# A change to a kernel

A Trainium2 kernel in raw Bass. Each change is traced through the code before it is run; then its result is given, and at the end why.

## The inputs

From the reference program:

~~~python
D_MODEL = 1024
BATCH = 1
SEQ = 512
DEPTH = 1
HEAD_DIM = 128
HEADS_PER_GROUP = 4
ATTN_GROUPS = ((128, 1), (512, 4), (2048, 16))
N_ATTN_GROUPS = len(ATTN_GROUPS)
ATTN_HEADS = HEADS_PER_GROUP * N_ATTN_GROUPS
ATTN_QK_WIDTH = ATTN_HEADS * HEAD_DIM
ATTN_OUT_WIDTH = HEADS_PER_GROUP * HEAD_DIM
BLOCK = 128
ROPE_THETA = 500000.0
ROPE_DIM = HEAD_DIM // 4
SSM_WIDTH = 512
SSM_GROUP = 16
SSM_GROUPS = SSM_WIDTH // SSM_GROUP
SSM_STATE = 64
DT_MIN = 0.001
DT_MAX = 0.1
D_FF = -(-8 * D_MODEL // (3 * 256)) * 256
PLE_DIM = 256
EPS = 1e-6
IN_WIDTH = 3 * ATTN_QK_WIDTH + SSM_WIDTH + 2 * D_MODEL
D_RNN = 1280
RNN_BLOCK = 64
N_RNN_BLOCKS = D_RNN // RNN_BLOCK
CONV_WIDTH = 4
LRU_C = 8.0
N_HEADS_MLA = 16
QK_NOPE = 64
QK_ROPE = 32
V_HEAD = 64
Q_LORA = 384
KV_LORA = 256
ROPE_THETA_2 = 10000.0
Q_BLOCK = 128
D_FF_2 = 2816
FFN_CONV = 3
D_IN = D_RNN + Q_LORA + KV_LORA + QK_ROPE + 2 * D_MODEL
_drawn_inputs = setup_inputs
def setup_inputs(seed=0):
    out = dict(first_inputs(seed))
    for name, value in second_inputs(seed + 1).items():
        if name != "x":
            out[name + "_2"] = value
    return out
def setup_inputs(seed=0):
    import zlib
    import numpy as np
    out = dict(_drawn_inputs(seed))
    spreads = {}
    factors = {'g_mix': 4.196,
     'a_re': 64.0,
     'a_im': 3.316,
     'log_dt': 3.399,
     'b_re': 4.681,
     'b_im': 4.644,
     'c_re': 4.599,
     'c_im': 4.662,
     'b_ada_2': 3.9,
     'norm1_g_2': 8.0,
     'conv_b_2': 7.179,
     'b_gate_a_2': 64.0,
     'b_gate_x_2': 59.294,
     'q_norm_g_2': 8.0,
     'w_uq_2': 2.888,
     'kv_norm_g_2': 8.0,
     'norm2_g_2': 8.0,
     'ffn_conv_b_2': 34.467,
     'final_g_2': 7.57}
    for name, (base, spread) in spreads.items():
        noise = np.random.default_rng([zlib.crc32(name.encode()), seed]).standard_normal(out[name].shape)
        drawn = base * np.exp(spread * noise) if base else spread * noise
        out[name] = __import__('jax').numpy.asarray(drawn.astype(out[name].dtype))
    for name, factor in factors.items():
        out[name] = (out[name] * factor).astype(out[name].dtype)
    return out
~~~

## The kernel

This version passes the check below. Parts that the changes do not touch are left out, as marked.

~~~python
import math
from contextlib import ExitStack
import numpy as np
import concourse.bass as bass
from concourse import mybir
F32 = mybir.dt.float32
F32R = mybir.dt.float32r
BF16 = mybir.dt.bfloat16
I32 = mybir.dt.int32
ALU = mybir.AluOpType
ACT = mybir.ActivationFunctionType
AX = mybir.AxisListType.X
ADD, SUB, MUL, MAX, MIN = ALU.add, ALU.subtract, ALU.mult, ALU.max, ALU.min
T = 512
CB = 8
# ... lines 16 to 25 left out
SMALL = [("g_mix", 8), ("g_ffn", 8), ("g_final", 8), ("n1", 8), ("n2", 8), ("gf2", 8), ("b_ada", 48),
         ("convw", 40), ("convb", 10), ("ba", 10), ("bx", 10), ("lru", 10), ("qg", 3), ("kg", 2),
         ("fcw", 132), ("fcb", 44), ("dskip", 4), ("are", 16), ("aim", 16), ("ldt", 16),
# ... lines 29 to 35 left out
HALF, S_N1, S_N2, S_GF = 94, 32, 40, 48
ST_M, ST_D, ST_1, ST_2, ST_R1, ST_R12, ST_V2, ST_K, ST_Q, ST_N3, ST_F, ST_SP, ST_MM, ST_MD = (
# ... lines 38 to 44 stand in the diff
        "angles": "ang ang1 ang2 rel wts lru_a mod pow bpad masks",
        "residual": "h_out h_fd h_pg h_o2 h_dn x2 fin",
        "gated": "ap ga_ev mg fu_ev pr_ev mg2_ev mg2 ua",
# ... lines 48 to 54 stand in the diff
class Counts:
    def __init__(self, nc, ctx):
        self.nc, self.ctx = nc, ctx
        self.sems, self.total, self.value, self.known = {}, {}, {}, None
# ... lines 59 to 63 left out
    def sig(self, kind, *key, by=1):
        name = SHARED.get(kind, kind)
        n = self.total.get(name, 0) + by
        self.total[name] = n
        if (kind,) + key in self.value:
            raise ValueError(f"{kind} {key} twice")
        self.value[(kind,) + key] = n
        return self.sem(kind), by
    def at(self, kind, *key):
        if self.known is None:
            return self.sem(kind), 1
        return self.sem(kind), self.known[(kind,) + key]
    def start(self):
        self.known, self.value, self.total = self.value, {}, {}
class Dry:
    def op(self, *a, **k):
        return self
    then_inc = wait_ge = matmul = transpose = activation = tensor_tensor = tensor_scalar = op
# ... lines 82 to 87 stand in the diff
YJ = range(22, 26)
Y_OP = [(26 + j, 22 + j) for j in range(4)]
LOW, HIGH, BB, CCP, PP, BL, CP, TT, BT, U4 = 30, 31, 32, 33, 34, (35, 36), 37, 40, (41, 42), 43
ER, EI, RW, DEC, BREP = 44, 45, 46, 47, (75, 76)
GR, GI, W1, W2, W3, H1, H2, Y4 = 48, 49, 50, 26, 27, 28, 29, 27
QT, KT, VT, VN, PT_, PR = (51, 54), (52, 55), (53, 56), (57, 58), (61, 62), (59, 60)
# ... lines 94 to 100 stand in the diff
HS = range(34, 42)
P_RAW, P_OP = (45, 46), [(47, 49), (48, 50)]
# ... lines 103 to 112 left out
QL, KL = [(49, 50), (30, 31), (72, 73)], [(32, 33), (47, 48)]
# ... lines 114 to 131 left out
def program(nc, blocks, wst, xT, pT, small, consts, pos1, pos2, cT, wadaT, bcmp, ccmp, gblk, spare, spare2, us, ys, out):
    ctx = ExitStack()
    with ctx:
# ... lines 135 to 141 left out
        ones = sb("ones", [128, 128])
# ... lines 143 to 155 left out
        B = [ctx.enter_context(nc.psum_tensor(f"bank{i}", [128, 512], F32))[:, :] for i in range(8)]
        counts = Counts(nc, ctx)
        sig, at = counts.sig, counts.at
        def now(kind):
            return counts.sem(kind), counts.total[kind]
        def F(i, n=1):
            return tf[i] if n == 1 else wide[i]
        def R(i):
            return tr[i]
        def col(name, i=0, n=1):
            return sm[:, SOFF[name] + i:SOFF[name] + i + n]
        def half(ap, c):
            return ap[:, 256 * c:256 * c + 256].rearrange("p (i c) -> p i c", i=16)
        first, done = {}, {}
        def made(name, m):
            return at("blk", done[name, m])
# ... lines 172 to 181 left out
        def tensor(e):
# ... lines 183 to 196 left out
            def proj(name, m, bank, ops, ks=None, k0=0, need=None):
                for k in range(len(ops)) if ks is None else ks:
                    if need:
                        e.wait_ge(*at("oplo", need, k))
                    hi, lo = ops[k]
                    blk(name, k0 + k, m, bank, R(hi), R(lo), k == 0, k == len(ops) - 1)
            def proj2(a, ma, ba, b, mb, bb, ops, need, k0=0):
                for k in range(len(ops)):
                    proj(a, ma, ba, ops, [k], k0, need)
                    proj(b, mb, bb, ops, [k], k0)
            def total(name, acc, bank, last=7):
                e.wait_ge(*at("acc", name, last))
                for j in range(4):
                    ins = e.matmul(bank[:, j:j + 1], F(acc)[:, j * 128:(j + 1) * 128], ones[:, 0:1], start=True, stop=True,
                                   skip_group_check=True)
                ins.then_inc(*sig("tot", name))
# ... lines 213 to 217 left out
            def total3(name, tmp, bank):
                e.wait_ge(*at("sq", name, 7))
# ... lines 220 to 223 left out
            def busy(bank, n):
                for _ in range(n):
                    e.matmul(bank[:, 128:256], ones[:, :], ones[:, :], start=True, stop=True)
            def spread(name, dg, bank):
                e.wait_ge(*at("dg", name))
                e.matmul(bank, ones[:, :], F(dg), start=True, stop=True).then_inc(*sig("rb", name))
            def turn(bank, tile, n, kind, *key):
                for c in range(n):
# ... lines 232 to 246 stand in the diff
                return at("gate", s - 36)
            def score(b, part):
                h, g = b // 3, b % 3
                q, k = F(QT[b % 2]), F(KT[b % 2])
                bank = B[2 + part]
                if part == 0:
# ... lines 253 to 268 left out
            def values(b):
                g = b % 3
                e.wait_ge(*at("pt1" if g == 0 else "pt0", b))
                vn, p0, p1 = F(VN[b % 2]), F(PT_[0]), F(PT_[1])
# ... lines 273 to 317 left out
            def rows(kind, g):
                bank = B[2 + g]
                if kind:
                    e.wait_ge(*at("rows_sb", 0, g))
# ... lines 322 to 328 left out
            def share(h):
                if h == 0:
                    e.wait_ge(*at("wts"))
                    e.wait_ge(*at("sel_r"))
                for g in range(3):
                    if h:
                        e.wait_ge(*at("omul", h - 1, g))
                    e.matmul(B[2 + g], R(SELR)[0:64, h * 128:(h + 1) * 128], R(SHARE[g])[0:64, :], start=True, stop=True).then_inc(*sig("bc", h, g))
# ... lines 337 to 348 stand in the diff
                        score(b, 0)
                    if att and part == 1 and b % 3 == 0:
                        score(b, 1)
                    if att and part == 2 and b % 3 == 0:
                        e.wait_ge(*at("p", b, 1))
                        turn(B[3], PR[1], 4, "ptr1", b)
                    proj("in", m, B[s % 2], N1, range(4, 8))
                    if part == 0:
                        if att:
# ... lines 358 to 363 stand in the diff
                    if part == 1 and phase == 1:
                        ssm_direct(j)
                    if part == 1 and att:
                        e.wait_ge(*at("vn", b))
                        e.wait_ge(*at("p", b, 0))
                        turn(B[4], PR[0], 3 if b % 3 == 0 else 4, "ptr0", b)
                    if part == 2:
# ... lines 371 to 388 left out
            ba, bb = bank("ap", 0), bank("ap", 1)
# ... lines 390 to 395 left out
            ba, bb = bank("h_out", 0), bank("h_out", 1)
# ... lines 397 to 405 left out
            for hf in range(2):
                for m in range(11 * hf, 11 * hf + 11):
                    ba, bb = bank("silu", m), bank("fu_ev", m)
# ... lines 409 to 413 left out
                for k in range(11):
                    if k == 0:
                        ba, bb = bank("h_fd", hf, 0), bank("h_fd", hf, 1)
# ... lines 417 to 421 left out
            ba, bb = bank("pg_s", 0), bank("pg_s", 1)
# ... lines 423 to 443 left out
            ba, bb = bank("conv", 0), bank("conv", 1)
# ... lines 445 to 462 left out
            for hf in range(2):
                bs = [bank("uv_a" if j % 2 else "uv_v", hf, j) for j in range(4)]
                for k in range(2):
# ... lines 466 to 475 left out
                    hi, lo = KL[k]
# ... lines 477 to 482 left out
            ba, bb = bank("pr_ev", 0), bank("pr_ev", 1)
# ... lines 484 to 639 left out
            ba, bb = bank2(0, "h_o2", 0), bank2(1, "h_o2", 1)
# ... lines 641 to 650 left out
            for hf in range(2):
                for m in range(11 * hf, 11 * hf + 11):
                    ba, bb = bank2(p, "cv_g", m), bank2(p + 1, "cv_u", m)
# ... lines 654 to 659 left out
                ba, bb = bank2(p, "h_dn", hf, 0), bank2(p + 1, "h_dn", hf, 1)
# ... lines 661 to 672 left out
        def scalar(e):
            ready = [0]
            def prep(b):
                for c in range(ready[0], min(b // CB + 3, NCHUNK)):
                    e.wait_ge(*at("w%d" % (c % NRAW), c))
                    if c >= NHL:
                        e.wait_ge(*at("blk", CB * (c - NHL + 1) - 1))
                    e.activation(whi[:, c % NHL * W:(c % NHL + 1) * W], raw[:, c % NRAW * W:(c % NRAW + 1) * W],
                                 ACT.Copy).then_inc(*sig("hi", c))
                    ready[0] = c + 1
            def start_of(name, m):
                prep(first.get((name, m), 0))
            def square(name, k, src, acc, tmp, scale=1.0):
                if k > 2:
                    e.wait_ge(*at("acc", name, k - 2))
# ... lines 688 to 717 stand in the diff
                if g:
                    parts = [(n, n * 128, 128) for n in range(4)]
                else:
                    parts = [[(0, 0, 128), (1, 128, 256)], [(2, 0, 256), (3, 256, 256)]][part]
                e.wait_ge(*at("neg", b, part))
                for n, o, w in parts:
                    c = ST_D + g * 16 + n * 4 + h
                    ins = e.activation(F(PR[part])[:, o:o + w], B[2 + part][:, o:o + w], ACT.Exp, scale=SCALE,
                                       bias=scl[:, 4 * (b % 2) + n:4 * (b % 2) + n + 1], accum_out=stat[:, c:c + 1])
                ins.then_inc(*sig("p", b, part))
            def gate(j):
                e.wait_ge(*made("in", 40 + j))
                e.activation(F(GATE[j]), B[j % 2], ACT.Copy if j < 7 else ACT.Sigmoid).then_inc(*sig("gate", j))
            def rows(kind, g):
# ... lines 732 to 735 left out
                e.activation(nat(F(ROWS[kind][g])[0:4, :], d), src, ACT.Copy).then_inc(*sig("rows_sb", kind, g))
# ... lines 737 to 739 left out
            def ssm_b(j):
                for c in range(2):
                    e.wait_ge(*at("bTp", j, c))
                    e.activation(F(BT[c]), B[5 + c], ACT.Copy).then_inc(*sig("bT", j, c))
# ... lines 744 to 749 left out
            def ssm_direct(j):
                e.wait_ge(*at("direct", j))
                t, b7 = (x.rearrange("p (k c) -> p k c", k=4) for x in (F(TT), B[7]))
                for r in range(4):
                    rs, o = slice(32 * r, 32 * r + 32), 32 * (3 - r)
                    e.activation(t[rs, :, o:128], b7[rs, :, 0:128 - o], ACT.Copy).then_inc(*sig("T", j, r))
            def ssm_y(j):
                e.wait_ge(*at("c", j))
                e.activation(F(Y4), B[7], ACT.Copy).then_inc(*sig("y4", j))
            for a in range(17):
# ... lines 760 to 766 stand in the diff
                    start_of("in", m0)
                else:
                    start_of("in", 40 + 3 * (a - 12))
                if 2 <= a <= 13:
                    d = DIL[(a - 2) % 3]
                    e.wait_ge(*at("pv", a - 2))
                    src = B[2] if d == 1 else B[2].rearrange("p (r l) -> p l r", r=d)
                    e.activation(nat(F(O[(a - 2) % 3][(a - 2) // 3]), d), src, ACT.Copy).then_inc(*sig("o_sb", a - 2))
                if 1 <= a <= 12:
                    d = DIL[b % 3]
                    e.wait_ge(*made("in", 24 + b % 3 * 4 + b // 3))
# ... lines 778 to 785 stand in the diff
                        e.activation(F(ROWS[0][g])[0:4, :], F(ROWS[0][g])[0:4, :], ACT.Exp, scale=SCALE).then_inc(*sig("rex", g))
                if a == 16:
                    attn_hi(2)
                if a < 12:
                    d = DIL[a % 3]
                    start_of("in", 12 + m0)
                    e.wait_ge(*made("in", m0))
                    if a:
                        e.wait_ge(*at("ropek", a - 1))
                    e.activation(F(RN)[0:32, :], B[3 * a % 2][0:32, :], ACT.Copy).then_inc(*sig("qn", a))
                    e.activation(perm(F(QT[a % 2]), d), nat(B[3 * a % 2], d), ACT.Copy).then_inc(*sig("q_sb", a))
# ... lines 797 to 799 left out
                if att:
                    e.wait_ge(*at("vtr", b))
                    e.activation(F(VN[b % 2]), B[4], ACT.Copy).then_inc(*sig("vn", b))
# ... lines 803 to 806 left out
                if a == 14:
                    e.wait_ge(*at("selp"))
# ... lines 809 to 814 stand in the diff
                                     ACT.Gelu_apprx_tanh).then_inc(*sig("gelu", y))
# ... lines 816 to 822 stand in the diff
                    e.wait_ge(*made("in", 12 + m0))
                    e.activation(F(RN)[32:64, :], B[(3 * a + 1) % 2][0:32, :], ACT.Copy).then_inc(*sig("kn", a))
                    e.activation(perm(F(KT[a % 2]), d), nat(B[(3 * a + 1) % 2], d), ACT.Copy).then_inc(*sig("k_sb", a))
# ... lines 826 to 828 left out
                if phase == 0:
# ... lines 830 to 1124 left out
            for hf in range(2):
                for m in range(11 * hf, 11 * hf + 11):
# ... lines 1127 to 1141 left out
                    e.activation(F(CU[m % 3]), B[(p + 1) % 4], ACT.Identity, bias=col("fcb", 22 + m),
                                 scale=col("fcw", 110 + m)).then_inc(*sig("cv1", m))
# ... lines 1144 to 1156 left out
        def vector(e):
            ready = [0]
            def prep(b):
                for c in range(ready[0], min(b // CB + 3, NCHUNK)):
                    ready[0] = c + 1
                    if not on_pool(c):
                        h = c % NHL * W
                        e.wait_ge(*at("hi", c))
                        e.tensor_tensor(wlo[:, h:h + W], raw[:, c % NRAW * W:(c % NRAW + 1) * W], whi[:, h:h + W].bitcast(F32),
                                        SUB).then_inc(*sig("lov", c))
            def start_of(name, m):
                prep(first.get((name, m), 0))
            def then(ins):
                ins.then_inc(*sig("dve", counts.total.get("dve", 0)))
                e.wait_ge(*now("dve"))
            def add_up(name, k, acc, tmp):
                e.wait_ge(*at("sq", name, k))
                if k > 1:
                    e.wait_ge(*at("acc", name, k - 1))
                e.tensor_tensor(F(acc), F(acc), F(tmp[k % 2]), ADD).then_inc(*sig("acc", name, k))
            def variance(name, bank, width, so):
                e.wait_ge(*at("tot", name))
                e.tensor_scalar(stat[:, so:so + 4], bank[:, 0:4], 1.0 / width, 1e-6, MUL, ADD).then_inc(*sig("var", name))
            def diagonal(name, so, tile):
                e.wait_ge(*at("rstd", name))
                e.tensor_tensor(F(tile).rearrange("p (j c) -> p j c", j=4), ident[:, :].unsqueeze(1).to_broadcast([128, 4, 128]),
                                stat[:, so:so + 4].unsqueeze(2).to_broadcast([128, 4, 128]), MUL).then_inc(*sig("dg", name))
            def low(name, k, src, hi, lo):
                e.wait_ge(*at("ophi", name, k))
                e.tensor_tensor(R(lo), src, R(hi).bitcast(F32), SUB).then_inc(*sig("oplo", name, k))
            def scaled(name, n, src, g, rb, w, ops):
                e.wait_ge(*at("rb", name))
                for k in range(n + 1):
                    if 3 <= k < n:
                        e.wait_ge(*at("oplo", name, k - 3))
                    if k < n:
                        e.scalar_tensor_tensor(out=F(w[k % len(w)]), in0=F(src[k]), scalar=g(k), in1=rb, op0=MUL,
# ... lines 1194 to 1199 stand in the diff
                        e.wait_ge(*at("oplo", name, k - 3))
                    if k < 8:
                        e.scalar_tensor_tensor(out=F(w[k % 3]), in0=F(HS[k]), scalar=scl[:, so + k:so + k + 1], in1=rb, op0=MUL,
                                               op1=MUL).then_inc(*sig("w", name, k))
                    if k:
                        hi, lo = ops[k - 1]
                        e.wait_ge(*at("ophi", name, k - 1))
                        e.scalar_tensor_tensor(out=R(lo), in0=F(w[(k - 1) % 3]), scalar=mod[:, sh + k - 1:sh + k],
                                               in1=R(hi).bitcast(F32), op0=ADD, op1=SUB).then_inc(*sig("oplo", name, k - 1))
            def sincos(kind, src, tmp):
# ... lines 1210 to 1216 left out
                then(e.scalar_tensor_tensor(out=tmp, in0=src, scalar=HALF_PI, in1=tmp, op0=ADD, op1=SUB))
                e.tensor_scalar(tmp, tmp, PI_IN, -PI_IN, MIN, MAX).then_inc(*sig(kind, 1))
            e.memset(ones[:, :], 1.0).then_inc(*sig("ones"))
            e.memset(scl[:, HALF:HALF + 1], -0.5).then_inc(*sig("half"))
            pv = [F(PP)[:, 16 * i:16 * i + 16] for i in range(32)]
            dt, x_, e_, ang, tmp, sn, cs, mag, bre, bim, nr, den, zre, zim, u1, u2, _, _, nxt_r, nxt_i, mag4 = pv[:21]
            lam = [F(HIGH)[:, 256 + 80 * c:336 + 80 * c].rearrange("p (n i) -> p n i", n=5) for c in range(2)]
            are, aim = col("are", 0, 16), col("aim", 0, 16)
# ... lines 1225 to 1308 stand in the diff
                e.wait_ge(*at("k_sb", a))
                if a:
# ... lines 1311 to 1318 left out
            def top(b, part):
                h, g = b // 3, b % 3
                bank = B[2 + part]
                e.wait_ge(*at("sc", b, part))
                if g:
                    then(e.tensor_reduce(stat[:, ST_M + g * 16 + h:ST_M + g * 16 + 16:4], bank.rearrange("p (n c) -> p n c", n=4),
                                         AX, MAX))
                    n0, n1 = 0, 4
                else:
                    n0, n1 = 2 * part, 2 * part + 2
# ... lines 1329 to 1345 left out
                    e.tensor_tensor(F(W2), B[5], F(EI), MUL).then_inc(*sig("ssm_t", j))
# ... lines 1347 to 1351 left out
                e.tensor_tensor_scan(F(W2), F(DEC), F(GI), 0.0, MUL, ADD).then_inc(*sig("scan", j))
            def ssm_y(j):
                e.wait_ge(*at("yj%d" % j, 3))
                e.scalar_tensor_tensor(out=F(YJ[j]), in0=F(U[j]), scalar=col("dskip", j), in1=F(YJ[j]), op0=MUL, op1=ADD).then_inc(
                    *sig("yt", j))
# ... lines 1357 to 1364 left out
                    e.tensor_tensor(s, s, mx, SUB).then_inc(*sig("rel", g))
# ... lines 1366 to 1386 left out
            def combine(h):
                for g in range(3):
                    e.wait_ge(*at("bc", h, g))
                    e.tensor_tensor(F(O[g][h]), F(O[g][h]), B[2 + g], MUL).then_inc(*sig("omul", h, g))
                e.wait_ge(*at("omul", h, 1))
                then(e.tensor_tensor(F(O[0][h]), F(O[0][h]), F(O[1][h]), ADD))
                e.wait_ge(*at("omul", h, 2))
                e.tensor_tensor(F(O[0][h]), F(O[0][h]), F(O[2][h]), ADD).then_inc(*sig("at_sum", h))
            for a in range(17):
# ... lines 1396 to 1402 stand in the diff
                    start_of("in", m0)
                else:
# ... lines 1405 to 1407 left out
                if phase == 1:
                    ssm_in(j, 0)
                if a == 14:
# ... lines 1411 to 1420 stand in the diff
                else:
# ... lines 1422 to 1427 stand in the diff
                    weights()
                if a == 15:
                    combine(1)
                if a == 16:
                    low("at", 2, F(O[0][2]), *AT[2])
# ... lines 1433 to 1449 stand in the diff
                if m >= 2:
                    start_of("ap", m)
                e.wait_ge(*(at("gsig", m) if m < 7 else at("gate", 7)))
                e.wait_ge(*made("ap", m))
                e.tensor_tensor(F(GATE[m]), F(GATE[m]), B[m % 4], MUL).then_inc(*sig("ap", m))
            for m in range(8):
                start_of("gb", m)
                if m:
                    low("mg", m - 1, F(GATE[m - 1]), *N1[m - 1])
# ... lines 1459 to 1461 left out
                e.wait_ge(*made("ga", m))
# ... lines 1463 to 1523 left out
                e.scalar_tensor_tensor(out=scl[:, S_N1:S_N1 + 8], in0=mod[:, 8:16], scalar=1.0, in1=col("n1", 0, 8), op0=ADD, op1=MUL)
# ... lines 1525 to 1827 left out
        def gpsimd(e):
            ready = [0]
            def prep(b):
                for c in range(ready[0], min(b // CB + 3, NCHUNK)):
                    ready[0] = c + 1
                    if on_pool(c):
                        h = c % NHL * W
                        e.wait_ge(*at("hi", c))
                        e.tensor_tensor(wlo[:, h:h + W], raw[:, c % NRAW * W:(c % NRAW + 1) * W], whi[:, h:h + W].bitcast(F32),
                                        SUB).then_inc(*sig("log", c))
            def start_of(name, m):
                prep(first.get((name, m), 0))
            def root(name, so):
                e.wait_ge(*at("var", name))
                st = stat[:, so:so + 4]
                e.tensor_tensor(st, st, scl[:, HALF:HALF + 1].to_broadcast([128, 4]), ALU.pow).then_inc(*sig("rstd", name))
            def then(ins):
                ins.then_inc(*sig("pool", counts.total.get("pool", 0)))
                e.wait_ge(*now("pool"))
            for t in BL:
                e.memset(F(t), 0.0)
# ... lines 1849 to 1856 stand in the diff
            wa, wb = F(48)[:, 0:256], F(48)[:, 256:512]
            def square():
                e.tensor_tensor(u1, cur_r, cur_r, MUL)
                e.tensor_tensor(u2, cur_i, cur_i, MUL)
                then(e.tensor_tensor(nxt, cur_r, cur_i, MUL))
                e.tensor_tensor(cur_r, u1, u2, SUB)
                then(e.tensor_tensor(cur_i, nxt, nxt, ADD))
            def powers(R_, I_, bits):
                e.memset(R_[:, :, 0:1], 1.0)
                then(e.memset(I_[:, :, 0:1], 0.0))
                for b in range(bits):
# ... lines 1868 to 1874 left out
                    then(e.tensor_tensor(R_[:, :, n:2 * n], w1, w2, SUB))
# ... lines 1876 to 1878 left out
                    square()
            e.wait_ge(*at("sin", 0))
            e.wait_ge(*at("cos", 0))
            e.tensor_copy(cur_r, cs)
            then(e.tensor_copy(cur_i, sn))
# ... lines 1884 to 1889 stand in the diff
            def product(j, n0, n, src, dst, conjugate):
                pairs = slice(4 * j, 4 * j + 4)
                t = [F(SW[x // 2])[:, 256 * (x % 2):256 * (x % 2) + 64 * n].rearrange("p (k n c) -> p k n c", k=4, n=n)
                     for x in range(4)]
                l_re, l_im = (x[:, n0:n0 + n, pairs].rearrange("p n k -> p k n").unsqueeze(3).to_broadcast([128, 4, n, 16])
                              for x in lam)
                s_re, s_im = (x[:, pairs, :].unsqueeze(2).to_broadcast([128, 4, n, 16]) for x in src)
# ... lines 1897 to 2017 left out
            root("fin", ST_F)
        def sync(e):
            ready = [0]
            def chunks(n):
                for c in range(ready[0], min(n, NCHUNK)):
                    ready[0] = c + 1
                    if c >= NRAW:
                        e.wait_ge(*lo_at(c - NRAW))
                    e.dma_start(raw[:, c % NRAW * W:(c % NRAW + 1) * W], wst[c]).then_inc(*sig("w%d" % (c % NRAW), c, by=16))
# ... lines 2027 to 2040 stand in the diff
                e.wait_ge(*at("us%d" % j))
                if j:
                    e.wait_ge(*at("c", j - 1))
                src = us[j].rearrange("(k q) (r c) -> q k r c", k=4, r=4)
                for r in range(4):
                    e.dma_start(F(U4)[32 * r:32 * r + 32, :].rearrange("q (k c) -> q k c", k=4), src[:, :, 3 - r, :]).then_inc(
                        *sig("u4", j, r, by=16))
            until("in", 0)
# ... lines 2049 to 2057 stand in the diff
                    load_u(j + 1)
                e.wait_ge(*at("ysd", j))
                dst = F(YJ[j]).rearrange("p (i c) -> p i c", i=4)
                src = ys[j].rearrange("(i q) (k c) -> q i k c", i=4, k=4)
                for k in range(4):
                    e.dma_start(dst[32 * k:32 * k + 32], src[:, :, k, :]).then_inc(*sig("yj%d" % j, k, by=16))
            until("in", 47)
            e.wait_ge(*at("rel", 0))
            e.dma_start(F(SELP)[0:64, :], consts[0:64, 640:1152]).then_inc(*sig("selp", by=16))
            until("ap", 7)
            for k in range(2):
                e.dma_start(F(P_RAW[k]), pT[k]).then_inc(*sig("pT%d" % k, by=16))
            for k in range(8):
                e.dma_start(F(HS[k]), xT[k]).then_inc(*sig("h%d" % k, 0, by=16))
            until("pp", 0)
            e.wait_ge(*made("ga", 7))
            e.dma_start(F(POS2).bitcast(I32), pos2[:, :]).then_inc(*sig("pos2", by=16))
            until("pp", 7)
            e.wait_ge(*at("rb", "n2"))
            e.dma_start(F(CR, 2), cT[:, :]).then_inc(*sig("cT", by=16))
            for m in range(48):
# ... lines 2079 to 2087 left out
                e.dma_start(F(WADA[m % 3], 2), wadaT[m]).then_inc(*sig("wa%d" % (m % 3), m, by=16))
# ... lines 2089 to 2124 left out
        with nc.Block() as block:
            @block.tensor
            def _(e):
                tensor(e)
            @block.scalar
            def _(e):
                scalar(e)
            @block.vector
            def _(e):
                vector(e)
            @block.gpsimd
            def _(e):
                gpsimd(e)
            @block.sync
            def _(e):
# ... lines 2140 to 2143 left out
def lay_out(x):
# ... lines 2145 to 2148 left out
    parts = dict(
        g_mix=columns(x["g_mix"], 8), g_ffn=columns(x["g_ffn"], 8), g_final=columns(x["g_final"], 8),
        n1=columns(x["norm1_g_2"], 8), n2=columns(x["norm2_g_2"], 8), gf2=columns(x["final_g_2"], 8),
# ... lines 2152 to 2165 left out
    consts = np.zeros((128, 1152), f)
# ... lines 2167 to 2175 left out
    for c, (bn, cn) in enumerate((("b_re", "c_re"), ("b_im", "c_im"))):
        for g in range(32):
            i, half = g // 2, g % 2
# ... lines 2179 to 2186 left out
    return dict(
# ... lines 2188 to 2190 left out
        bcmp=bc.reshape(128, 512), ccmp=cc.reshape(128, 512), gblk=gb.reshape(5, 128, 512))
# ... lines 2192 to 2232 left out
~~~

## The check

Each version is built for the chip and then run in the instruction-level simulator with its race detector on. The run must end, and the outputs must be finite and agree with the reference within bounds. A version can fail by a data race, a semaphore race, a deadlock, NaN or inf, wrong values, a read of memory that it has not written, or a refusal by the build. The simulator fills memory that was never written with NaN and refuses most reads of bytes that still belong to an earlier tile.

## Change 1, to the kernel above

~~~diff
--- before.py
+++ after.py
@@ -38,7 +38,7 @@
     0, 48, 96, 100, 104, 108, 112, 116, 120, 124, 128, 132, 202, 218)
 SHARED = {}
 for _sem, _kinds in {
-        "copied": "u bT ple lat grnn uv_a gmla rows_sb sel_r vn T y4 brep qn q_sb kn k_sb v_sb",
+        "copied": "rb_sb bT ple lat grnn uv_a gmla rows_sb sel_r vn T y4 brep qn q_sb kn k_sb v_sb",
         "sigmoids": "gate gsig gb_s pg_s lru_r lru_i grnn_s gmla_s",
         "tables": "dt sin cos lru_z cr gelu rex",
         "lru_act": "lru_t lru_e lru_q",
@@ -48,7 +48,7 @@
         "lru_dve": "lru_m lru_b lru_h conv krsh kr_set",
         "ssm_pool": "rot bz bl cp state pow share0", "lru_pool": "lru_ix lru_x",
         "roped": "ropes ropeq ropek",
-        "ssm_dve": "ssm_t scan yt lam",
+        "ssm_dve": "ssm_t scan yt lam u",
         "turned": "bTp vtr ptr0 ptr1 rows"}.items():
     for _kind in _kinds.split():
         SHARED[_kind] = _sem
@@ -82,6 +82,7 @@
     scalar_tensor_tensor = tensor_copy = memset = tensor_reduce = tensor_tensor_reduce = op
     tensor_tensor_scan = stream_shuffle = reciprocal = dma_start = op
 X_RAW = range(51, 59)
+XG, RBS = [(22, 23), (24, 25), (26, 27), (28, 29), (67, 68), (69, 70), (71, 72), (73, 74)], 66
 N1 = [(2 * k, 2 * k + 1) for k in range(8)]
 U = range(16, 20)
 RC1, RS1 = 20, 21
@@ -94,7 +95,7 @@
 O = [[63 + 4 * g + h for h in range(4)] for g in range(3)]
 AT = [(O[1][h], O[2][h]) for h in range(4)]
 RN, RW2, SW = 77, 78, (46, 79)
-ROWS = ((20, 21, 78), (79, 51, 52))
+ROWS = ((20, 21, 78), (58, 51, 52))
 MX, SELP, SELR, SHARE = 75, 54, 42, (35, 36, 41)
 GATE = [57, 53, 77, 55, 56, 76, 59, 60, 61, 62, 58, 79, 51, 52, 75, 54]
 SIG, NORMED = (43, 44), (42, 43, 44)
@@ -232,15 +233,17 @@
                     ins = e.transpose(bank[:, c * 128:(c + 1) * 128], F(tile)[:, c * 128:(c + 1) * 128], ident[:, :])
                 ins.then_inc(*sig(kind, *key))
             e.wait_ge(*at("ones"))
-            total("n1", 59, B[6])
-            spread("n1", 60, B[7])
-            proj2("in", 36, B[0], "in", 37, B[1], N1, "n1")
-            for j in (2, 3):
-                e.wait_ge(*at("u", j - 2))
-                proj("in", 36 + j, B[j - 2], N1)
+            for _ in range(9):
+                e.matmul(B[7][:, 0:128], ones[:, :], ones[:, :], start=True, stop=True)
+            for k in range(8):
+                e.wait_ge(*at("oplo", "xg", k))
+                for j in range(4):
+                    proj("in", 36 + j, B[4 + j], XG, [k])
+                if k == 4:
+                    total("n1", 59, B[2])
+                if k == 5:
+                    spread("n1", 60, B[3])
             def free_a(s):
-                if s < 0:
-                    return at("u", 4 + s)
                 a, part = s // 3, s % 3
                 if a < 12:
                     return at(("q_sb", "k_sb", "v_sb")[part], a)
@@ -337,12 +340,16 @@
             for a in range(17):
                 b = a - 1
                 att = 0 <= b < 12
-                j, phase = (a - 2) // 3, (a - 2) % 3
+                j, phase = (a - 3) // 3, (a - 3) % 3
                 if not 0 <= j < 4:
                     phase = None
                 for part in range(3):
                     s = 3 * a + part
                     m = part * 12 + a % 3 * 4 + a // 3 if a < 12 else 40 + s - 36
+                    if a == 0 and part < 2:
+                        if part == 0:
+                            proj2("in", 0, B[0], "in", 12, B[1], N1, "n1")
+                        continue
                     e.wait_ge(*free_a(s - 2))
                     proj("in", m, B[s % 2], N1, range(4))
                     if att and part == 0:
@@ -358,6 +365,8 @@
                             e.wait_ge(*at("v_sb", b))
                             if b:
                                 e.wait_ge(*at("pt0", b - 1))
+                            else:
+                                e.wait_ge(*at("u", 3))
                             turn(B[4], VT[b % 2], 4, "vtr", b)
                     if part == 1 and phase == 0:
                         ssm_turn(j)
@@ -688,30 +697,34 @@
                 e.activation(F(acc if k == 0 else tmp[k % 2]), src, ACT.Square, scale=scale).then_inc(*sig("sq", name, k))
             e.wait_ge(*at("small"))
             e.activation(F(PP)[:, 0:16], col("ldt", 0, 16), ACT.Exp).then_inc(*sig("dt"))
-            for k in range(8):
-                e.wait_ge(*at("io%d" % k, 0))
-                square("n1", k, F(X_RAW[k]), 59, (60, 61))
-            e.wait_ge(*at("ang", 0))
-            e.activation(F(PP)[:, 80:96], F(PP)[:, 48:64], ACT.Sin).then_inc(*sig("sin", 0))
-            e.wait_ge(*at("ang", 1))
-            e.activation(F(PP)[:, 96:112], F(PP)[:, 64:80], ACT.Sin).then_inc(*sig("cos", 0))
-            prep(-CB)
+            prep(-2 * CB)
+            for k in range(9):
+                if k < 8:
+                    e.wait_ge(*at("io%d" % k, 0))
+                    e.activation(R(XG[k][0]), F(X_RAW[k]), ACT.Copy, scale=col("g_mix", k)).then_inc(*sig("ophi", "xg", k))
+                if k == 1:
+                    e.wait_ge(*at("ang", 0))
+                    e.activation(F(PP)[:, 80:96], F(PP)[:, 48:64], ACT.Sin).then_inc(*sig("sin", 0))
+                    e.wait_ge(*at("ang", 1))
+                    e.activation(F(PP)[:, 96:112], F(PP)[:, 64:80], ACT.Sin).then_inc(*sig("cos", 0))
+                if k in (2, 4):
+                    prep(4 * k - 2 * CB)
+                if k:
+                    square("n1", k - 1, F(X_RAW[k - 1]), 59, (60, 61))
+            prep(CB)
             def halves(name, n, w, ops):
                 for k in range(n):
                     e.wait_ge(*at("w", name, k))
                     e.activation(R(ops[k][0]), F(w[k % len(w)]), ACT.Copy).then_inc(*sig("ophi", name, k))
+                    if name == "n1" and k in (1, 5):
+                        prep((k // 4 + 2) * CB)
             halves("n1", 8, (62, 63, 65), N1)
-            prep(8)
+            e.activation(F(RBS), B[3], ACT.Copy).then_inc(*sig("rb_sb"))
+            prep(4 * CB)
             e.wait_ge(*at("ang1", 0))
             e.activation(F(RS1), F(43), ACT.Sin).then_inc(*sig("sin", 1))
             e.wait_ge(*at("ang1", 1))
             e.activation(F(RC1), F(44), ACT.Sin).then_inc(*sig("cos", 1))
-            for j in range(4):
-                if j >= 2:
-                    start_of("in", 36 + j)
-                e.wait_ge(*made("in", 36 + j))
-                e.activation(F(U[j]).rearrange("p (r c) -> p c r", r=4), B[j % 2].rearrange("p (c r) -> p c r", r=4),
-                             ACT.Copy).then_inc(*sig("u", j))
             def exps(b, part):
                 g = b % 3
                 h = b // 3
@@ -760,7 +773,7 @@
                 b = a - 1
                 att = 0 <= b < 12
                 m0 = a % 3 * 4 + a // 3
-                j, phase = (a - 2) // 3, (a - 2) % 3
+                j, phase = (a - 3) // 3, (a - 3) % 3
                 if not 0 <= j < 4:
                     phase = None
                 if a < 12:
@@ -778,8 +791,8 @@
                     e.activation(perm(F(VT[b % 2]), d), nat(B[(3 * b + 2) % 2], d), ACT.Copy).then_inc(*sig("v_sb", b))
                 if a > 12:
                     gate(3 * (a - 12) - 1)
-                if a in (5, 8, 11, 14):
-                    ssm_y((a - 5) // 3)
+                if a in (6, 9, 12, 15):
+                    ssm_y((a - 6) // 3)
                 if a == 14:
                     for g in range(3):
                         e.wait_ge(*at("rel", g))
@@ -809,6 +822,7 @@
                     e.activation(R(SELR)[0:64, :], F(SELP)[0:64, :], ACT.Copy).then_inc(*sig("sel_r"))
                 if a == 15:
                     attn_hi(0)
+                if a == 16:
                     for y in range(4):
                         e.wait_ge(*at("yt", y))
                         e.activation(F(U[y]).rearrange("p (c r) -> p r c", r=4), F(YJ[y]).rearrange("p (r c) -> p r c", r=4),
@@ -816,7 +830,6 @@
                     for y in range(4):
                         e.wait_ge(*at("gelu", y))
                         e.activation(R(Y_OP[y][0]), F(U[y]), ACT.Copy).then_inc(*sig("ophi", "y", y))
-                if a == 16:
                     attn_hi(3)
                 if a < 12:
                     start_of("in", 24 + m0)
@@ -1194,6 +1207,8 @@
                                                op1=MUL).then_inc(*sig("w", name, k))
                     if k:
                         low(name, k - 1, F(w[(k - 1) % len(w)]), *ops[k - 1])
+                    if name == "n1" and k in (2, 6):
+                        prep((k // 4 + 2) * CB)
             def modulated(name, rb, w, ops, so, sh):
                 for k in range(9):
                     if 3 <= k < 8:
@@ -1225,84 +1240,100 @@
             e.wait_ge(*at("dt"))
             then(e.tensor_tensor(ang, aim, dt, MUL))
             sincos("ang", ang, tmp)
-            e.wait_ge(*at("sq", "n1", 0))
-            for k in range(1, 8):
-                add_up("n1", k, 59, (60, 61))
-            variance("n1", B[6], 1024, ST_1)
             prep(-2 * CB)
+            for k in range(8):
+                hi, lo = XG[k]
+                e.wait_ge(*at("ophi", "xg", k))
+                e.scalar_tensor_tensor(out=R(lo), in0=F(X_RAW[k]), scalar=col("g_mix", k), in1=R(hi).bitcast(F32), op0=MUL,
+                                       op1=SUB).then_inc(*sig("oplo", "xg", k))
+                if k in (2, 4):
+                    prep(4 * k - 2 * CB)
+                if k >= 2:
+                    add_up("n1", k - 1, 59, (60, 61))
+            add_up("n1", 7, 59, (60, 61))
+            prep(CB)
+            variance("n1", B[2], 1024, ST_1)
             e.wait_ge(*at("ident"))
             diagonal("n1", ST_1, 60)
-            prep(-CB)
-            scaled("n1", 8, X_RAW, lambda k: col("g_mix", k), B[7], (62, 63, 65), N1)
+            scaled("n1", 8, X_RAW, lambda k: col("g_mix", k), B[3], (62, 63, 65), N1)
             e.wait_ge(*at("pos1"))
             then(e.tensor_copy(F(RS1), F(43).bitcast(I32)))
             then(e.tensor_scalar(F(43), F(RS1), col("if1"), None, MUL))
             sincos("ang1", F(43), F(44))
-            prep(8)
-            then(e.tensor_tensor(x_, are, dt, MUL))
-            then(e.tensor_scalar(x_, x_, 1.0 / 256, None, MUL))
-            then(e.tensor_scalar(e_, x_, 1.0 / 720, 1.0 / 120, MUL, ADD))
-            for c in (1.0 / 24, 1.0 / 6, 0.5, 1.0):
-                then(e.tensor_tensor(e_, e_, x_, MUL))
-                then(e.tensor_scalar(e_, e_, c, None, ADD))
-            then(e.tensor_tensor(e_, e_, x_, MUL))
-            for _ in range(8):
-                then(e.scalar_tensor_tensor(out=e_, in0=e_, scalar=2.0, in1=e_, op0=ADD, op1=MUL))
-            then(e.tensor_scalar(mag, e_, 1.0, None, ADD))
             e.wait_ge(*at("cst"))
             e.tensor_copy(identb[:, :], F(64)[:, 0:128])
             e.tensor_copy(maskb[:, :], F(64)[:, 128:512]).then_inc(*sig("masks"))
-            start_of("in", 38)
-            e.wait_ge(*at("sin", 0))
-            e.wait_ge(*at("cos", 0))
-            e.tensor_tensor(bre, mag, cs, MUL)
-            e.tensor_tensor(bim, mag, sn, MUL)
-            e.tensor_tensor(den, are, are, MUL)
-            then(e.tensor_tensor(u1, aim, aim, MUL))
-            e.tensor_scalar(nr, bre, 1.0, None, SUB)
-            then(e.tensor_tensor(den, den, u1, ADD))
-            e.reciprocal(den, den)
-            e.tensor_tensor(zre, nr, are, MUL)
-            e.tensor_tensor(u1, bim, aim, MUL)
-            e.tensor_tensor(zim, bim, are, MUL)
-            then(e.tensor_tensor(u2, nr, aim, MUL))
-            e.tensor_tensor(zre, zre, u1, ADD)
-            then(e.tensor_tensor(zim, zim, u2, SUB))
-            e.tensor_tensor(zre, zre, den, MUL)
-            then(e.tensor_tensor(zim, zim, den, MUL))
-            start_of("in", 39)
+            def u_out(j):
+                e.wait_ge(*made("in", 36 + j))
+                if j == 0:
+                    e.wait_ge(*at("rb_sb"))
+                e.tensor_tensor(F(U[j]).rearrange("p (r c) -> p c r", r=4), B[4 + j].rearrange("p (c r) -> p c r", r=4),
+                                F(RBS).rearrange("p (c r) -> p c r", r=4), MUL).then_inc(*sig("u", j))
+            u_out(0)
+            u_out(1)
+            start_of("in", 24)
             e.wait_ge(*at("sin", 1))
             e.wait_ge(*at("cos", 1))
             then(e.tensor_scalar(F(RS1), F(RS1), col("sg1"), None, MUL))
-            e.wait_ge(*at("bcmp"))
-            b_re, b_im = half(F(45), 0), half(F(45), 1)
-            q_re, q_im, w_re, w_im = half(F(46), 0), half(F(46), 1), half(F(47), 0), half(F(47), 1)
-            bb = [half(F(BB), 0), half(F(BB), 1)]
-            zr_b = zre.unsqueeze(2).to_broadcast([128, 16, 16])
-            zi_b = zim.unsqueeze(2).to_broadcast([128, 16, 16])
-            e.tensor_tensor(q_re, b_re, zr_b, MUL)
-            e.tensor_tensor(w_re, b_im, zi_b, MUL)
-            e.tensor_tensor(q_im, b_im, zr_b, MUL)
-            then(e.tensor_tensor(w_im, b_re, zi_b, MUL))
-            e.tensor_tensor(bb[0], q_re, w_re, SUB)
-            e.tensor_tensor(bb[1], q_im, w_im, ADD)
-            (lr_, li_) = lam
-            e.memset(lr_[:, 0, :], 1.0)
-            e.memset(li_[:, 0, :], 0.0)
-            e.tensor_copy(lr_[:, 1, :], bre)
-            then(e.tensor_copy(li_[:, 1, :], bim))
-            for n in (2, 3, 4):
-                e.tensor_tensor(u1, lr_[:, n - 1, :], bre, MUL)
-                e.tensor_tensor(u2, li_[:, n - 1, :], bim, MUL)
-                e.tensor_tensor(nxt_r, lr_[:, n - 1, :], bim, MUL)
-                then(e.tensor_tensor(nxt_i, li_[:, n - 1, :], bre, MUL))
-                e.tensor_tensor(lr_[:, n, :], u1, u2, SUB)
-                then(e.tensor_tensor(li_[:, n, :], nxt_r, nxt_i, ADD))
-            then(e.tensor_tensor(mag4, mag, mag, MUL))
-            e.tensor_tensor(mag4, mag4, mag4, MUL)
-            e.wait_ge(*at("ccmp"))
-            e.tensor_scalar(F(CCP)[:, 256:512], F(CCP)[:, 256:512], -1.0, None, MUL).then_inc(*sig("lam"))
-            start_of("in", 0)
+            def decay():
+                then(e.tensor_tensor(x_, are, dt, MUL))
+                then(e.tensor_scalar(x_, x_, 1.0 / 256, None, MUL))
+                then(e.tensor_scalar(e_, x_, 1.0 / 720, 1.0 / 120, MUL, ADD))
+                for c in (1.0 / 24, 1.0 / 6, 0.5, 1.0):
+                    then(e.tensor_tensor(e_, e_, x_, MUL))
+                    then(e.tensor_scalar(e_, e_, c, None, ADD))
+                then(e.tensor_tensor(e_, e_, x_, MUL))
+                for _ in range(8):
+                    then(e.scalar_tensor_tensor(out=e_, in0=e_, scalar=2.0, in1=e_, op0=ADD, op1=MUL))
+                then(e.tensor_scalar(mag, e_, 1.0, None, ADD))
+                e.wait_ge(*at("sin", 0))
+                e.wait_ge(*at("cos", 0))
+                e.tensor_tensor(bre, mag, cs, MUL)
+                e.tensor_tensor(bim, mag, sn, MUL)
+                e.tensor_tensor(den, are, are, MUL)
+                then(e.tensor_tensor(u1, aim, aim, MUL))
+                e.tensor_scalar(nr, bre, 1.0, None, SUB)
+                then(e.tensor_tensor(den, den, u1, ADD))
+                e.reciprocal(den, den)
+                e.tensor_tensor(zre, nr, are, MUL)
+                e.tensor_tensor(u1, bim, aim, MUL)
+                e.tensor_tensor(zim, bim, are, MUL)
+                then(e.tensor_tensor(u2, nr, aim, MUL))
+                e.tensor_tensor(zre, zre, u1, ADD)
+                then(e.tensor_tensor(zim, zim, u2, SUB))
+                e.tensor_tensor(zre, zre, den, MUL)
+                then(e.tensor_tensor(zim, zim, den, MUL))
+            def inputs():
+                e.wait_ge(*at("bcmp"))
+                b_re, b_im = half(F(45), 0), half(F(45), 1)
+                q_re, q_im, w_re, w_im = half(F(46), 0), half(F(46), 1), half(F(47), 0), half(F(47), 1)
+                bb = [half(F(BB), 0), half(F(BB), 1)]
+                zr_b = zre.unsqueeze(2).to_broadcast([128, 16, 16])
+                zi_b = zim.unsqueeze(2).to_broadcast([128, 16, 16])
+                e.tensor_tensor(q_re, b_re, zr_b, MUL)
+                e.tensor_tensor(w_re, b_im, zi_b, MUL)
+                e.tensor_tensor(q_im, b_im, zr_b, MUL)
+                then(e.tensor_tensor(w_im, b_re, zi_b, MUL))
+                e.tensor_tensor(bb[0], q_re, w_re, SUB)
+                e.tensor_tensor(bb[1], q_im, w_im, ADD)
+            def step_powers():
+                u1, u2, nxt_r, nxt_i = pv[14], pv[15], pv[18], pv[19]
+                (lr_, li_) = lam
+                e.memset(lr_[:, 0, :], 1.0)
+                e.memset(li_[:, 0, :], 0.0)
+                e.tensor_copy(lr_[:, 1, :], bre)
+                then(e.tensor_copy(li_[:, 1, :], bim))
+                for n in (2, 3, 4):
+                    e.tensor_tensor(u1, lr_[:, n - 1, :], bre, MUL)
+                    e.tensor_tensor(u2, li_[:, n - 1, :], bim, MUL)
+                    e.tensor_tensor(nxt_r, lr_[:, n - 1, :], bim, MUL)
+                    then(e.tensor_tensor(nxt_i, li_[:, n - 1, :], bre, MUL))
+                    e.tensor_tensor(lr_[:, n, :], u1, u2, SUB)
+                    then(e.tensor_tensor(li_[:, n, :], nxt_r, nxt_i, ADD))
+                then(e.tensor_tensor(mag4, mag, mag, MUL))
+                e.tensor_tensor(mag4, mag4, mag4, MUL)
+                e.wait_ge(*at("ccmp"))
+                e.tensor_scalar(F(CCP)[:, 256:512], F(CCP)[:, 256:512], -1.0, None, MUL).then_inc(*sig("lam"))
             def rope(a):
                 d = DIL[a % 3]
                 n, w = F(RN)[0:64, :], F(RW2)[0:64, :]
@@ -1396,7 +1427,7 @@
                 b = a - 1
                 att = 0 <= b < 12
                 m0 = a % 3 * 4 + a // 3
-                j, phase = (a - 2) // 3, (a - 2) % 3
+                j, phase = (a - 3) // 3, (a - 3) % 3
                 if not 0 <= j < 4:
                     phase = None
                 if a < 12:
@@ -1411,10 +1442,10 @@
                     relative()
                 if a == 15:
                     combine(0)
+                if a == 16:
+                    combine(3)
                     for y in range(4):
                         ssm_y(y)
-                if a == 16:
-                    combine(3)
                     low("at", 1, F(O[0][1]), *AT[1])
                 if a < 12:
                     start_of("in", 12 + m0)
@@ -1422,6 +1453,10 @@
                     start_of("in", 41 + 3 * (a - 12))
                 if att and b % 3 == 0:
                     top(b, 1)
+                if a == 1:
+                    inputs()
+                if a == 2:
+                    step_powers()
                 if phase == 1:
                     ssm_in(j, 1)
                 if a == 14:
@@ -1433,17 +1468,21 @@
                 if a < 12:
                     start_of("in", 24 + m0)
                     rope(a)
+                    if a == 0:
+                        u_out(2)
+                        u_out(3)
+                        decay()
                 else:
                     start_of("in", 42 + 3 * (a - 12))
                 if phase == 1:
                     ssm_scan(j)
                 if a == 15:
-                    for y in range(4):
-                        low("y", y, F(U[y]), *Y_OP[y])
                     combine(2)
                     low("at", 0, F(O[0][0]), *AT[0])
                 if a == 16:
                     low("at", 3, F(O[0][3]), *AT[3])
+                    for y in range(4):
+                        low("y", y, F(U[y]), *Y_OP[y])
             prep(first.get(("in", 55), 0))
             prep(first.get(("ap", 0), 0) + 8)
             for m in range(8):
@@ -1849,8 +1888,6 @@
             e.memset(F(DEC), 0.0)
             e.memset(F(TT), 0.0)
             e.memset(F(CP, 3)[:, 0:1280], 0.0).then_inc(*sig("bz"))
-            e.wait_ge(*at("half"))
-            root("n1", ST_1)
             lr, li = half(F(LOW), 0), half(F(LOW), 1)
             hr, hi_ = (F(HIGH)[:, 128 * c:128 * c + 128].rearrange("p (i t) -> p i t", i=16) for c in range(2))
             sn, cs, cur_r, cur_i, mag4, u1, u2, nxt = (F(PP)[:, 16 * i:16 * i + 16] for i in (5, 6, 16, 17, 20, 21, 22, 23))
@@ -1884,6 +1921,8 @@
             square()
             square()
             powers(lr, li, 4)
+            e.wait_ge(*at("half"))
+            root("n1", ST_1)
             powers(hr, hi_, 3)
             lam = [F(HIGH)[:, 256 + 80 * c:336 + 80 * c].rearrange("p (n i) -> p n i", n=5) for c in range(2)]
             bb = [half(F(BB), 0), half(F(BB), 1)]
@@ -2027,14 +2066,16 @@
             def until(name, m):
                 chunks(chunk_at(name, m) + 6)
             e.dma_start(sm[:, :], small[:, :]).then_inc(*sig("small", by=16))
+            chunks(1)
             for k in range(8):
                 e.dma_start(F(X_RAW[k]), xT[k]).then_inc(*sig("io%d" % k, 0, by=16))
+                if k in (2, 4):
+                    chunks(k // 2 + 1)
             e.dma_start(ident[:, :], consts[:, 0:128]).then_inc(*sig("ident", by=16))
-            chunks(2)
+            chunks(4)
             e.dma_start(F(43).bitcast(I32), pos1[:, :]).then_inc(*sig("pos1", by=16))
-            chunks(3)
+            chunks(5)
             e.dma_start(F(64), consts[:, 0:512]).then_inc(*sig("cst", by=16))
-            chunks(4)
             e.dma_start(F(45), bcmp[:, :]).then_inc(*sig("bcmp", by=16))
             e.dma_start(F(CCP), ccmp[:, :]).then_inc(*sig("ccmp", by=16))
             def load_u(j):
@@ -2049,9 +2090,11 @@
             for j in range(4):
                 e.wait_ge(*at("u", j))
                 e.dma_start(us[j], F(U[j])).then_inc(*sig("us%d" % j, by=16))
+            until("in", 25)
+            e.wait_ge(*at("sin", 1))
             load_u(0)
             for j in range(4):
-                until("in", (3 * j + 5) % 3 * 4 + (3 * j + 5) // 3 if j < 3 else 46)
+                until("in", (3 * j + 6) % 3 * 4 + (3 * j + 6) // 3 if j < 2 else 40 + 9 * (j - 2))
                 e.wait_ge(*at("y4", j))
                 e.dma_start(ys[j], F(Y4)).then_inc(*sig("ysd", j, by=16))
                 if j < 3:
~~~

### Trace

1. The diff, hunk by hunk.
   - `u` moves from `copied` to `ssm_dve`; `rb_sb` joins `copied`.
   - New `XG` pairs (tiles 22-29, 67-74) and `RBS` (66).
   - `ROWS[1][0]` goes from 79 to 58.
   - PE: nine warm-up matmuls in B[7]. `in` 36-39 accumulate in B[4..7] from `XG`, with `total` in B[2] and `spread` in B[3].
   - PE: `in` 0 and 12 run through `proj2`. The SSM phases move one `a` later. `turn` waits `u 3` at b=0.
   - ScalarE: `ophi xg`, squares interleaved, prep points moved, `RBS` copy, u copies removed, `ssm_y` at 6, 9, 12, 15, gelu at 16.
   - VectorE: `oplo xg`, `u_out`, and `decay`, `inputs`, `step_powers` at a=0, 1, 2. The y work moves to a=16.
   - Pool: `root("n1")` after `powers(lr, li, 4)`.
   - Sync: chunk and `load_u` timing changed.

2. Semaphore ownership. `u` is now signalled only in `u_out` on VectorE, and `ssm_t scan yt lam` are VectorE signals too. `rb_sb` is signalled by ScalarE, as are the other printed kinds of `copied`. Each count has one writer in program order, so no wait can be met by another engine's increment.

3. First trips of the weight stream. `prep(-2 * CB)` gives range(0, 1), chunk 0. At k=2, b=-8 gives chunk 1; at k=4, b=0 gives chunk 2; `prep(CB)` gives chunk 3. PE takes blocks 4k..4k+3, so k=0 uses chunk 0, k=2 chunk 1, k=4 chunk 2 and k=7 chunk 3. Each low part is issued with no need of a later PE result. Sync loads chunk 0 before x, chunks 1 and 2 inside the x loop, then 3 and 4.

4. Can the norm chain stall? PE at k=4 waits `acc n1 7`. VectorE reaches it from `sq` signals, and ScalarE's square k waits only `acc k-2`; VectorE issues `add_up(k-1)` one step behind. At k=5 PE waits `dg`, which needs `rstd`. Pool now gives that after waiting `sin 0` and `cos 0`. ScalarE issues those at k=1, from `ang`, signalled before VectorE's xg loop. The edges that return to PE, such as `total`, lead only to instructions issued before its wait, so the chain closes.

5. Does `start_of("in", 24)` on VectorE, before the a-loop, wait for a ScalarE cast that waits for VectorE? `in` 0 and 12 fill blocks 32-47, so `in` 24 starts at 48 and prep covers chunks 6-8. ScalarE has chunk 6 from `prep(4 * CB)`. Chunks 7 and 8 come at its a=0 `start_of("in", 24 + m0)`. Before it stand `made in 0` and the q copies, with `ang1` already signalled. PE can finish `in` 0 and 12 from chunks 4 and 5, prepared inside `halves` and `scaled`. This closes for the printed waits; `NHL`, `NRAW` and `on_pool` are left out.

6. Bank B[3]: `scaled` reads it on VectorE and `e.activation(F(RBS), B[3], ACT.Copy)` on ScalarE. The Trainium skill's PSUM page says two engines reading one bank and quadrant collide. ScalarE issues the copy after `halves`, which waited `w n1 7`, the completion of VectorE's last read of B[3]. Next writer: score(0, 1). VectorE waited `rb_sb` in `u_out(0)` before `rope(0)`, whose result the score needs. B[2] (variance) is ordered likewise.

7. Banks B[4..7]. `u_out(2)` and `u_out(3)` read B[6] and B[7] after rope(0). The next write of B[4] is the v turn at b=0, now behind `at("u", 3)`. SSM turns into B[5] and B[6] start at a=3, after that PE wait. The warm-up in B[7] precedes `in` 39 on the same queue, and block k=0 has start set, so stale sums are cleared.

8. Accumulation and arithmetic. The four `in` groups and the two short results each hold a bank of their own, so no first matmul clears another's bits. `XG` holds x times g_mix, split into hi and lo. The column factor from B[3] multiplies the result in `u_out`, with both inputs and output indexed by the same (c, r) token split. Only one PSUM input is used. The value equals the old projection to rounding.

9. `XG` tiles. YJ (22-25) and W2..H2 (26-29) are written from a=3 on. O[1][0]=67 is written at a=3 after `pv`. PE read all `XG` before `in` 0. `RBS`=66 is O[0][3], written at a=11, long after `u 3`. X_RAW (51-58) is overwritten by q_sb 0 only after `made in 0`, which needs all of `scaled`.

10. Tile 43: `load_u` writes U4 while ScalarE may still read it for the sine. Sync now waits `sin 1` explicitly, and VectorE's cosine read of 43 precedes `u 0`, which sync also waits. Closed.

11. Moved parameters. `decay` writes pv 7-15 with `then` between dependent groups. `inputs` uses 46 and 47 as scratch after `rstd`, so Pool's DEC memset is past. `step_powers` names the same pv 14, 15, 18, 19. Pool's use of bb and lam follows `lam`, now at a=2. SSM starts at a=3. Whether Pool owes work before `lam` is left out.

12. Late end. SSM j=3 runs at a=12, 13, 14. `c 3` feeds `ssm_y(3)` at a=15, then ysd, yj3, and VectorE's `ssm_y` at a=16. ScalarE's gelu and `ophi y` follow in a=16, and `low("y", ...)` comes last. Sync's targets are in 2, in 3, in 40 and in 49, which is a=6, 9, 12, 15, matching y4, so chunks for those steps are loaded ahead.

13. Reused tiles at a=14: SHARE 35, 36, 41 and SELR 42 overlap BL and BT. MX 75 overlaps BREP, and GATE[5]=76 does too. j=3's turned and B operands belong to phases 0 and 1 (a=12, 13) as far as shown. `ROWS[1][0]`=58 leaves 79 to the Pool product; VN[1] is last used by b=11, before `rows(1, 0)`. GATE[10]=58 comes at a=15, behind the weights step at a=14. The exact reads are left out.

14. Weighing. No printed line gives a certain fault. The riskiest new access is the second reader of B[3], closed by `e.wait_ge(*at("w", name, k))` at k=7. Residual risk lies in Pool's later `lam` wait and in tile reuse at a=14. The forecast is a pass.

Verdict before the run: it passes the check (chance of passing: 70 in 100).

### Result

The version deadlocked.

~~~text
DeadlockException: Deadlock detected!
simulate(): machine quiescent with 30 timeline(s) still parked — deadlock:
  core 0 I-12123: parked on SemWait { wait: SyncWait { sync_type: semaphore, id: 150, ant_name: Some("s_hi"), wait_mode: sem_ge_imm, wait_value: Some(51), wait_reg: None }, receive_overhead_ns: 7 }
  core 0 I-15023: parked on SemWait { wait: SyncWait { sync_type: semaphore, id: 194, ant_name: Some("s_var"), wait_mode: sem_ge_imm, wait_value: Some(2), wait_reg: None }, receive_overhead_ns: 35 }
[cut]
~~~

## Trying a fix

The printed part, cut after two lines, shows `s_hi` at 51, the cast of chunk 50, and `s_var` at 2, the next norm. Chunk 50 is s=46; VectorE asks for it from `start_of("in", 42 + 3 * (a - 12))` at a=14, so ScalarE is likely stuck earlier in a=14. There it waits `selp`. Sync issues `selp` only after its j loop, whose j=3 trip waits `y4 3`. The changed line `ssm_y((a - 6) // 3)` signals that at a=15, behind the `selp` wait: a cycle. Before, `ssm_y(3)` came first in a=14. A repair must issue `selp` before sync waits for `y4 3`, and before `until("in", 49)`, whose extra chunks may need low parts beyond the stall. Moving sync's load keeps the later SSM schedule.

~~~diff
--- before.py
+++ after.py
@@ -2095,4 +2095,8 @@
             load_u(0)
             for j in range(4):
+                if j == 3:
+                    until("in", 47)
+                    e.wait_ge(*at("rel", 0))
+                    e.dma_start(F(SELP)[0:64, :], consts[0:64, 640:1152]).then_inc(*sig("selp", by=16))
                 until("in", (3 * j + 6) % 3 * 4 + (3 * j + 6) // 3 if j < 2 else 40 + 9 * (j - 2))
                 e.wait_ge(*at("y4", j))
@@ -2105,7 +2109,4 @@
                 for k in range(4):
                     e.dma_start(dst[32 * k:32 * k + 32], src[:, :, k, :]).then_inc(*sig("yj%d" % j, k, by=16))
-            until("in", 47)
-            e.wait_ge(*at("rel", 0))
-            e.dma_start(F(SELP)[0:64, :], consts[0:64, 640:1152]).then_inc(*sig("selp", by=16))
             until("ap", 7)
             for k in range(2):
~~~

`selp` now needs only `rel 0` and the chunks of `until("in", 47)`, as before the change, so ScalarE can pass a=14 and signal `y4 3` at a=15. Tile 54 was last read as QT[1] for b=11, and VectorE waited for that score before `relative`. The signal is still given once. The remaining risk is a race that the deadlock hid, chiefly tiles 35, 36, 41, 42, 75 and 76 at a=14, whose readers are partly left out. Chance of passing: 77 in 100.

The patched version passed the check.

The run confirms that issuing `selp` earlier ends the deadlock, and no race showed; the patched version was not run on a chip. The patch cures the fault. It puts the wait for `rel 0` and the `selp` load ahead of the chunks past `until("in", 47)`. "A repair must issue `selp`" earlier was too strict: ScalarE's `sel_r` copy, with its wait, might move behind `ssm_y` at a=15 instead. Whether PE then meets its `sel_r` wait only after `c 3` stands in lines left out, and that was not run. `ssm_y(3)` did not come "first in a=14": the gate copy preceded it. Nor does `selp` need "only `rel 0`" and chunks: sync's j=2 trip precedes it, and before the change the j=3 trip with its `y4 3` wait did too, so "as before the change" is wrong as well.

## Why change 1 failed

The deciding rule comes from the code: each block's stream stops at its own `wait_ge`, and nothing queued behind it on that engine is issued. Before the change, `ssm_y(3)` stood earlier in the body of a=14 than the `selp` wait, which let sync leave its loop. A chip would hang too, since the cycle lies in real semaphore waits; that was not run.

The trace in hindsight. Step 12 went wrong. It followed "`c 3` feeds `ssm_y(3)` at a=15, then ysd, yj3" and checked only that sync's chunk targets were far enough ahead. It assumed that ScalarE reaches a=15 freely. The `selp` wait, its load and the old and new `ssm_y` conditions are all printed, so writing the two queues side by side for a=14 and j=3 shows the cycle before any run.

Step 13 looked at tiles reused at a=14, not at the waits there. Step 14 therefore placed the residual risk wrongly, in Pool's `lam` wait and tile reuse; the patched version passed with both as they were. Its "No printed line gives a certain fault" is false, since the printed lines hold the whole cycle, and so its forecast of a pass was wrong.

Step 3 has a smaller slip: with four blocks per k and `CB = 8`, PE first needs chunk 3 at k=6 (blocks 24 to 27), not k=7. It does not affect the result. Step 11 is incomplete where it says that `decay` writes pv 7-15: it also writes `x_` and `e_`, which are pv 1 and 2. The deadlock does not turn on that.

To carry over. When a change moves a signal to a later trip of an engine's loop, list every wait that engine now meets before the signal. Then check that none of their producers is queued behind a wait for that same signal, directly or through waits on other engines, DMA loads on the sync queue included.
